# A change to a kernel

A Trainium2 kernel in Tile. Each change is traced through the code before it is run; then its result is given, and at the end why.

## The inputs

From the reference program:

~~~python
D_MODEL = 1024
BATCH = 1
SEQ = 512
DEPTH = 1
D_INNER = 2 * D_MODEL
SSD_HEAD_DIM = 64
SSD_HEADS = D_INNER // SSD_HEAD_DIM
SSD_GROUPS = 4
SSD_HEADS_PER_GROUP = SSD_HEADS // SSD_GROUPS
SSD_STATE = 128
CONV_WIDTH = 4
CHUNK = 128
XBC_WIDTH = D_INNER + 2 * SSD_GROUPS * SSD_STATE
DT_MIN = 0.001
DT_MAX = 0.1
POOL_WINDOWS = (2, 4, 8, 16)
POOL_GROUPS = len(POOL_WINDOWS)
POOL_WIDTH = D_MODEL
POOL_GROUP_WIDTH = POOL_WIDTH // POOL_GROUPS
N_BRANCHES = 2
D_FF = 4 * D_MODEL
N_MOD = 6
NORM_EPS = 1e-5
IN_SPLITS = (D_INNER,
             D_INNER + XBC_WIDTH,
             D_INNER + XBC_WIDTH + SSD_HEADS,
             D_INNER + XBC_WIDTH + SSD_HEADS + POOL_WIDTH)
IN_COLS = IN_SPLITS[-1] + N_BRANCHES * D_MODEL
DEPTH_2 = 2
CHUNK_2 = 64
N_META = 16
Q_BLOCK = 128
N_A = max(1, DEPTH_2 // 2)
N_B = DEPTH_2 - N_A
N_HEADS = 8
A_HEAD_DIM = D_MODEL // N_HEADS
A_KV_HEADS = 2
IDX_HEADS = 8
IDX_DIM = 64
TOPK_MAX = 256
A_Q = N_HEADS * A_HEAD_DIM
D_FF_2 = 2816
def setup_inputs(seed=0):
    out = dict(first_inputs(seed))
    for name, value in second_inputs(seed + 1).items():
        if name != "x":
            out[name + "_2"] = value
    return out
def setup_inputs(seed=0):
    import zlib
    import numpy as np
    out = dict(_drawn_inputs(seed))
    spreads = {}
    factors = {'conv_b': 6.65,
     'qn_a_2': 8.0,
     'kn_a_2': 8.0,
     'kn_b_2': 7.225,
     'qn_b_2': 8.0,
     'lam_q1_2': 64.0,
     'lam_k1_2': 64.0,
     'lam_q2_2': 8.0,
     'lam_k2_2': 5.276,
     'conv_b_2': 5.967,
     'subln_b_2': 2.734}
    for name, (base, spread) in spreads.items():
        noise = np.random.default_rng([zlib.crc32(name.encode()), seed]).standard_normal(out[name].shape)
        drawn = base * np.exp(spread * noise) if base else spread * noise
        out[name] = __import__('jax').numpy.asarray(drawn.astype(out[name].dtype))
    for name, factor in factors.items():
        out[name] = (out[name] * factor).astype(out[name].dtype)
    return out
~~~

## The kernel

This version passes the check below. Parts that the changes do not touch are left out, as marked.

~~~python
import math
import numpy as np
import concourse.bass as bass
import concourse.tile as tile
from concourse import mybir
from concourse.masks import make_identity
F32 = mybir.dt.float32
F32R = mybir.dt.float32r
AF = mybir.ActivationFunctionType
ALU = mybir.AluOpType
ADD, SUB, MUL, MAX = ALU.add, ALU.subtract, ALU.mult, ALU.max
D = 1024
S = 512
META = 16
T = S + META
TB = 528
KD = D // 128
NEG = -1e30
GONE = -3e38
CHUNKS = 4
FF2 = 2816
NT2 = FF2 // 128
LAM_INIT = 0.8 - 0.6 * math.exp(-0.3)
BUCKET_EDGES = (8, 12, 16, 23, 32, 46, 64, 91)
KPARTS = (8, 8, 6)
# ... lines 26 to 31 stand in the diff
HB, METAS = 4, (3, 5, 7)
LATE, BEGUN, MORE = 8 // (KD - HB), 2, 6
MAKE = 0
ENDP = 0
SCORES, FILL_S, TOP_S = (8, 2, 2, 2, 2), 0.5, 0
N0, SUM1, ROW1, F = 2, 3, 6, 3
POOL = 71
ZQ = 3
SQ = {0: lambda k: None, 1: lambda k: k.pol, 2: lambda k: k.dve}
# ... lines 41 to 56 left out
def _buckets():
    i = np.arange(128)[:, None]
    u = np.arange(TB)[None, :]
# ... lines 60 to 64 left out
def _prep(I):
# ... lines 66 to 68 left out
    A["xT"] = xT.reshape(KD, 128, S)
# ... lines 70 to 72 left out
    w = I["w_in"][0]
# ... lines 74 to 76 left out
    A["w_in"] = _w_tiles(np.concatenate(
        [dt, dt, dt, dt, g[:, :640], xbc[:, di:], xbc[:, :di], g[:, 640:], u, z], axis=1))
    A["w_bs"] = _w_tiles(I["w_branch_ssd"][0])
    A["pool_w"] = np.concatenate([_w_tiles(I["pool_w"][0, i]) for i in range(4)], axis=0)
    A["w_bp"] = _w_tiles(I["w_branch_pool"][0])
    A["w_out"] = _w_tiles(I["w_out"][0])
# ... lines 83 to 99 left out
    A["bias"] = I["rel_table_2"][_buckets()].transpose(2, 0, 1)
    cols, n = [], 0
    def vec(name, a):
        nonlocal n
        VEC[name] = (n, a.shape[1])
        cols.append(a)
# ... lines 106 to 138 left out
class Weights:
# ... lines 140 to 158 left out
    def scale(self, n):
        k = self.k
        for i in range(self.scaled, n):
            if len(self.plan[i]) == 3:
# ... lines 163 to 165 left out
                (k.dve if kt < KD else k.pol)(w3, w3, gain[:, :, None].to_broadcast([128, kt, n_ // kt]), MUL)
# ... lines 167 to 181 left out
    def get(self, key):
        i = self.used
        assert self.plan[i][0] == key, (self.plan[i][0], key)
        self.used += 1
        self.make(i + 1)
        self.load()
        return self.ready.pop(i)
    def prefetch(self):
        self.make(self.used + self.SPLIT)
        self.load()
class K:
# ... lines 193 to 198 left out
    def t(self, dt=F32, name="t", n=TB):
        x = self.pool.tile([128, TB], dt, name=name, tag="t")
        return x[:, :n] if n != TB else x
    def dve(self, out, in0, in1, op):
        self.nc.vector.tensor_tensor(out, in0, in1, op=op)
    def pol(self, out, in0, in1, op):
        self.nc.gpsimd.tensor_tensor(out, in0, in1, op=op)
    def ts(self, out, x, a, b, op0, op1=None):
        if op1 is None:
            self.nc.vector.tensor_scalar(out, x, a, b, op0=op0)
        else:
            self.nc.vector.tensor_scalar(out, x, a, b, op0=op0, op1=op1)
    def act(self, out, x, f=AF.Identity, **k):
        self.nc.scalar.activation(out, x, f, **k)
    def mm(self, out, a, b, start=True, stop=True):
        self.nc.tensor.matmul(out, a, b, start=start, stop=stop)
    def stt(self, out, in0, scalar, in1, op0, op1, **k):
        self.nc.vector.scalar_tensor_tensor(out, in0, scalar, in1, op0=op0, op1=op1, **k)
    def lo(self, out, x, hi, eng=None):
        (eng or self.nc.vector).tensor_tensor(out, x, hi.bitcast(F32), op=SUB)
    def split(self, x, n=TB, name="a", eng=None):
# ... lines 220 to 231 left out
    def gemm(self, name, i, xs, segs, hooks=None, k0=0, k1=None, hold=False):
        K_ = len(xs)
        k1 = K_ if k1 is None else k1
        for k in range(k0, k1):
            if k % 8 == 0 and (name, i, k) not in self.open:
                self.open[name, i, k] = self.W.get((name, i, k))
            if hooks and k in hooks:
                hooks[k]()
            unit = self.open[name, i, k - k % 8]
            hi, lo = (u[:, (k % 8) * 128:(k % 8) * 128 + 128] for u in unit)
            xh, xl = xs[k]
            for j, (w, x) in enumerate(((hi, xh), (hi, xl), (lo, xh))):
                for ps, sl in segs:
                    self.mm(ps, w, x[:, sl], k == 0 and j == 0, k == K_ - 1 and j == 2)
            if not hold and (k % 8 == 7 or k == K_ - 1):
                del self.open[name, i, k - k % 8]
                self.W.prefetch()
# ... lines 249 to 252 left out
    def mm1(self, name, i, xs, hooks=None):
        ps = self.psum.tile([128, 512], F32, name="mm", tag="mm", bufs=3)
        self.gemm(name, i, xs, [(ps, slice(0, S))], hooks)
        return ps
    def split_bank(self, n, name="mm"):
# ... lines 258 to 266 left out
    def col_sums(self, acc, cols):
        ps = self.sm("ssp")
        for j, c in enumerate(cols):
            self.mm(ps[:, j:j + 1], acc[:, c:c + 128], self.ones[:, 0:1])
        return ps[:, :len(cols)]
    def rsqrt(self, out, x, n_feat, eps):
        self.act(out, x, AF.Sqrt, bias=self.eps[eps][:out.shape[0]], scale=1.0 / n_feat)
        self.nc.vector.reciprocal(out, out)
    def sqrt_table(self):
        x = self.small.tile([128, 1], F32, name="warm", tag="warm")
        self.act(x, self.ones[:, 0:1], AF.Sqrt)
    def exp_table(self):
        x = self.small.tile([128, 1], F32, name="warm", tag="warm")
        self.act(x, self.ones[:, 0:1], AF.Exp)
# ... lines 281 to 286 left out
        (eng or self.nc.vector).tensor_tensor(acc, acc, sq, op=ADD)
        return acc
    def plan(self):
        A, p = self.A, []
        u = lambda name, i, src=None: p.extend(self.units(name, i, A[name][i] if src is None else src))
        for k in range(KD):
            p.append((("w_in0", k), A["w_in"][0:6, :, k, :].rearrange("m p c -> p m c")))
# ... lines 294 to 304 stand in the diff
            for m in range(16):
                u("w_up", 16 * half + m)
            for m in range(KD):
                u(f"w_down", (m, half), A["w_down"][m][:, 16 * half:16 * half + 16, :])
        for i in range(5):
            u("w_ia", i)
        for j in range(3):
            p.append((("w_va", j), A["w_va"][:, 3 * j:min(3 * j + 3, KD), :].rearrange("p k n -> p (k n)")))
# ... lines 313 to 318 left out
        head = lambda name, i, g: p.append(self.units(name, i, A[name][i])[0] + (lambda: g(0, 8),))
        head("w_kb", 0, kvg)
        for i in range(8):
# ... lines 322 to 324 left out
            if i % 2 == 0:
                for j in range(2):
                    p.append((("w_vb", i // 2, j), A["w_vb"][i // 2][j].rearrange("p k n -> p (k n)"),
# ... lines 328 to 330 left out
        for m in range(KD):
            p.append((("w_ob", m), A["w_ob"][m][:, 0:HB, :].rearrange("p k c -> p (k c)")))
        for m in range(0, KD, LATE):
            p.append((("w_ob2", m), A["w_ob"][m:m + LATE, :, HB:KD, :].rearrange("m p k c -> p m (k c)")))
# ... lines 335 to 344 left out
    def build(self):
        tc, nc = self.tc, self.nc
        with tc.tile_pool(name="consts", bufs=1) as self.consts, \
                tc.tile_pool(name="small", bufs=3) as self.small, \
                tc.tile_pool(name="wp", bufs=4) as self.wp, \
                tc.tile_pool(name="pool", bufs=POOL) as self.pool, \
                tc.tile_pool(name="dram", bufs=1, space=bass.MemoryType.DRAM) as self.dram, \
# ... lines 352 to 362 left out
            self.W = Weights(self, self.plan())
            self.block2(*self.block1())
    def mod_steps(self, j0, j1):
# ... lines 366 to 372 left out
        def step(i, by=None):
            c = self.cs[:, 512 * (i % 2):512 * (i % 2) + 512]
            total = self.modp[:, 2 * j0 + i:2 * j0 + i + 1]
            if by == "pool":
                self.pol(pieces[i], pieces[i], c, MUL)
# ... lines 378 to 401 left out
    def rows1(self, r):
        ps = self.sm("rb")
        for j, c in enumerate(self.TOK4):
            self.mm(ps[:, c:c + 128], r[:, j:j + 1].to_broadcast([128, 128]), self.ident)
        return ps
    def rtok(self, acc, n_feat, eps=1e-5):
        ps = self.col_sums(acc, self.TOK4)
        r = self.small.tile([128, 8], F32, name="rtok", tag="rtok")
        self.rsqrt(r[:, :4], ps, n_feat, eps)
        return r
    def block1(self):
        nc, A, v, t, stt, dve, act = self.nc, self.A, self.v, self.t, self.stt, self.dve, self.act
        with self.tc.tile_pool(name="psum1", bufs=1, space=bass.MemoryType.PSUM) as self.psum, \
                self.tc.tile_pool(name="b1", bufs=1) as b1:
            self.banks, self.b1 = False, b1
            self.cs = b1.tile([128, 1024], F32, name="cs")
            self.junk = [t(mybir.dt.bfloat16, "junk", 512) for _ in range(2)]
            self.mod = b1.tile([128, 48], F32, name="mod")
            self.modp = b1.tile([128, 96], F32, name="modp")
            nc.sync.dma_start(self.cs, A["c"].partition_broadcast(128))
            xs = []
            for k in range(KD):
                x = t(F32, "x", S)
                nc.sync.dma_start(x, A["xT"][k])
                xs.append(x)
            nc.sync.dma_start(self.vecs, A["vecs"])
            la, sa, _, n = self.mod_steps(8, 16)
            lb, sb, _, _ = self.mod_steps(0, 8)
# ... lines 430 to 433 left out
            for k in range(self.W.RAW):
                ada(k)
                self.W.load(k + 1)
            ada(self.W.RAW)
            make_identity(nc, self.ident)
            for i in range(2):
# ... lines 440 to 442 left out
                self.ts(self.cs[:, q], self.cs[:, q], 0.5, None, MUL)
                stt(self.cs[:, q], th, 1.0, self.cs[:, q], ADD, MUL)
            nc.scalar.preload_act_table_set(LN_EXP)
            ps, rs = self.sm("ssp"), t(F32, "rs", S)
            acc = None
            for k in range(KD):
                acc = self.add_square(acc, xs[k])
                if k % 4 == 3:
                    self.mm(ps, self.ones, acc, k == 3, k == KD - 1)
                    acc = None
            act(rs, ps, AF.Ln, bias=self.eps[1e-5], scale=1.0 / D)
            act(rs, rs, AF.Exp, scale=-0.5)
            am = b1.tile([128, 8], F32, name="am")
            P = [self.psum.tile([128, 512], F32, name=tag, tag=tag, bufs=3 if tag == "mm" else 1)
                 for tag in ("mm", "mm", "mm", "yd", "yo", "st")]
            h = [(t(F32R, "hh", S), t(F32R, "hl", S)) for _ in range(KD)]
            def dots(k):
                if k:
                    sb(2 * k + 1, "pool")
                sa(2 * k)
                yield
                sb(2 * k + 1, "act" if k else None)
                sa(2 * k + 1)
                sb(2 * k)
# ... lines 467 to 470 left out
            for _ in dots(0):
                self.W.make(1)
            for k in range(KD):
                if k + self.W.RAW + 1 < KD:
                    ada(k + self.W.RAW + 1)
# ... lines 476 to 478 left out
                act(h[k][0], x, bias=b)
                ahead = dots(k + 1) if k < KD - 1 else iter(())
                next(ahead, None)
                self.stt(h[k][1], x, b, h[k][0].bitcast(F32), ADD, SUB)
                self.W.make(k + 2)
                for _ in ahead:
                    pass
                hi, lo = self.W.get(("w_in0", k))
                for j, ps in enumerate(P):
                    c = slice(128 * j, 128 * j + 128)
                    for i, (w, y) in enumerate(((hi, h[k][0]), (hi, h[k][1]), (lo, h[k][0]))):
                        self.mm(ps, w[:, c], y, k == 0 and i == 0, k == KD - 1 and i == 2)
                if k == 3:
                    self.consts1(b1)
            self.W.prefetch()
            self.P = P
            mix, gm = self.mixer(h, b1)
            self.tail1(mix, gm, b1)
            hs, acc1, acc2, hg = self.mlp1()
        return hs, acc1, acc2, hg
    def shifted(self, h, x, b):
        self.act(h[0], x, bias=b)
        self.stt(h[1], x, b, h[0].bitcast(F32), ADD, SUB)
    def consts1(self, b1):
        nc = self.nc
        o = VEC["cw0"][0]
        self.cwh = b1.tile([128, 120], F32, name="cwh")
# ... lines 506 to 514 stand in the diff
    def softplus_scan(self, ps):
        nc, stt, dve, ts = self.nc, self.stt, self.dve, self.ts
        x, e, z, p = [self.t(F32, f"dt{i}", 128) for i in range(4)]
        a, acs = self.t(F32, "a", 128), self.t(F32, "acs", 128)
        self.act(self.acol, self.v("a_log"), AF.Exp)
        for c in range(CHUNKS):
            q = slice(32 * c, 32 * c + 32)
            ts(x[q], ps[q, 128 * c:128 * c + 128], self.v("dt_bias")[q], None, ADD)
        stt(e, x, -1.0, x, MUL, MAX)
        self.act(e, e, AF.Exp, scale=-1.0)
        def first():
            ts(z, e, 2.0, None, ADD)
# ... lines 527 to 529 left out
            ts(p, e, 1.0 / 17, None, MUL)
# ... lines 531 to 533 left out
        def third():
            stt(z, p, 1.0, z, ADD, MUL)
            ts(x, x, 0.0, None, MAX)
            stt(x, z, 2.0, x, MUL, ADD)
            ts(a, x, self.acol, -1.0, MUL, MUL)
            nc.vector.tensor_tensor_scan(acs, self.ones, a, 0.0, op0=MUL, op1=ADD)
            self.acs_d = self.dram.tile([128, 128], F32, name="acs_d")
            nc.sync.dma_start(self.acs_d, acs)
        def fourth():
# ... lines 543 to 551 stand in the diff
        w = lambda j: self.cwh[:, 24 * j + i:24 * j + i + 1]
        c, th, y = self.t(F32, "cv", S), self.t(F32, "th", S), self.t(F32, "xbc", S)
        self.act(c, ps, bias=w(4), scale=w(3))
        for j in (1, 2, 3):
            stt(c[:, j:], ps[:, :S - j], w(3 - j), c[:, j:], MUL, ADD)
        self.act(th, c, AF.Tanh)
        stt(y, th, 1.0, c, ADD, MUL)
        return y
    def ssd_load(self, c, g):
        t, nc = self.t, self.nc
        cc = 32 * c + 8 * g
        flat = self.acs_d.rearrange("h l -> (h l)")
        u = {"c": c, "g": g, "cc": cc, "tok": slice(128 * c, 128 * c + 128), "E": []}
        for i in range(2):
            e = t(F32, "E", 512)
            r0 = (cc + 4 * i) * 128
            nc.sync.dma_start(e, flat[r0:r0 + 512].partition_broadcast(128))
            u["E"].append(e)
        if c:
            u["ea"] = t(F32, "ea", 512)
            for hh in range(2):
                src = bass.AP(tensor=flat.tensor, offset=flat.offset + (cc + hh) * 128,
# ... lines 574 to 576 left out
    @staticmethod
    def h3(x, n=8):
        return x.rearrange("p (h l) -> p h l", h=n)
    def ssd_in(self, u):
        nc, h3 = self.nc, self.h3
        c, g, cc, tok = u["c"], u["g"], u["cc"], u["tok"]
        B, C, X = self.xbc[g], self.xbc[4 + g], self.xbc[8 + 4 * g:12 + 4 * g]
# ... lines 584 to 590 stand in the diff
        for i in range(4):
            nc.tensor.transpose(tp[:, 128 * i:128 * i + 128], X[i][:, tok], self.ident)
        dec = self.small.tile([128, 16], F32, name="dec", tag="dec")
        for i, e in enumerate(u["E"]):
            lst = h3(e, 4)[:, :, 127:128].rearrange("p h l -> p (h l)")
            self.dve(dec[:, 4 * i:4 * i + 4], lst, self.acs_tok[:, cc + 4 * i:cc + 4 * i + 4], SUB)
            nc.vector.tensor_copy(dec[:, 8 + 4 * i:12 + 4 * i], lst)
        self.act(dec, dec, AF.Exp)
# ... lines 599 to 609 stand in the diff
            nc.scalar.copy(bt, sb[:, 128:256])
            u["bt"] = bt
            u["xw"] = self.t(F32, "xw", 512)
            self.pol(h3(u["xw"]), h3(u["xdt"]), dec[:, 0:8, None].to_broadcast([128, 8, 64]), MUL)
        if c:
            self.act(u["ea"], u["ea"], AF.Exp)
    def ssd_mask(self, u):
        for e in u["E"]:
            self.dve(self.h3(e, 4), self.h3(e, 4), u["sc"][:, None, :].to_broadcast([128, 4, 128]), MUL)
    def ssd_out(self, u):
        c, g, E, xdt = u["c"], u["g"], u["E"], u["xdt"]
        yd = u["yd"] = self.psum.tile([128, 512], F32, name="yd", tag="yd")
        if c:
            yo = u["yo"] = self.psum.tile([128, 512], F32, name="yo", tag="yo")
            for i in range(4):
                self.mm(yo[:, 128 * i:128 * i + 128], self.state[g][:, 128 * i:128 * i + 128],
                        self.xbc[4 + g][:, u["tok"]])
        for h in range(8):
            self.mm(yd[64 * (h % 2):64 * (h % 2) + 64, 128 * (h // 2):128 * (h // 2) + 128],
                    xdt[:, 64 * h:64 * h + 64], E[h // 4][:, 128 * (h % 4):128 * (h % 4) + 128])
        if c < CHUNKS - 1:
            st = u["st"] = self.psum.tile([128, 512], F32, name="st", tag="st")
            self.mm(st, u["bt"], u["xw"])
    def ssd_end(self, u):
        c, g, h3 = u["c"], u["g"], self.h3
# ... lines 635 to 640 left out
        if c == 0:
            self.state[g] = self.t(F32, "state", 512)
            self.nc.scalar.copy(self.state[g], u["st"])
        elif c < CHUNKS - 1:
            s = self.state[g]
            self.pol(h3(s), h3(s), u["dec"][:, 8:16, None].to_broadcast([128, 8, 64]), MUL)
            self.dve(s, s, u["st"], ADD)
    def ssd_add(self, u):
        for i in range(4):
            n = 4 * u["g"] + i
            X = self.xbc[8 + n][:, u["tok"]]
            self.stt(X, X, self.v("d_skip", n), u["y"][:, 128 * i:128 * i + 128], MUL, ADD)
# ... lines 653 to 672 stand in the diff
        res = []
        for m in range(2):
            ps = self.psum.tile([128, 512], F32, name="mm", tag="mm", bufs=3)
            for k in range(2):
                c = slice(((gi % 2) * 4 + 2 * m + k) * 128, ((gi % 2) * 4 + 2 * m + k) * 128 + 128)
                for j, (w, x) in enumerate(((0, 0), (0, 1), (1, 0))):
                    self.mm(ps, unit[w][:, c], ps_[k][x], k == 0 and j == 0, k == 1 and j == 2)
            sc = self.v("pool_scale", 2 * gi + m)
            hi, lo = self.t(F32R, "yph", S), self.t(F32R, "ypl", S)
            self.act(hi, ps, scale=sc)
            self.stt(lo, ps, sc, hi.bitcast(F32), MUL, SUB)
            res.append((hi, lo))
        return res
    def mixer(self, h, b1):
        nc, t, stt, dve, act = self.nc, self.t, self.stt, self.dve, self.act
        self.softplus_scan(self.P[0])
        gates = []
        def gate(ps):
            th = t(F32, "gate", S)
            act(th, ps, AF.Tanh, scale=0.5)
            gates.append(th)
# ... lines 694 to 696 left out
        for i in range(24):
            if i == 22:
                self.ssd_in(U[0])
                self.ssd_mask(U[0])
            self.xbc.append(self.conv_silu(self.mm1("w_in", 6 + i, h), i))
            self.run()
            if i == 14:
                U = [self.ssd_load(0, 0)]
            if i == 18:
                U.append(self.ssd_load(0, 1))
# ... lines 707 to 715 stand in the diff
            else:
                pool_in(U_ORDER[i - 11])
            if i < 14:
                U.append(self.ssd_load(*divmod(i + 2, 4)))
            if i < 15:
                self.ssd_in(U[i + 1])
            self.ssd_out(U[i])
            self.ssd_end(U[i])
            if i < 15:
# ... lines 725 to 752 stand in the diff
        def rows(g):
            rr[g] = self.rows1(rr[g])
        def norm(g, *tiles):
            for i in tiles:
                n, y = 4 * g + i, self.xbc[8 + 4 * g + i]
                stt(y, y, self.v("ssd_norm", n), rr[g], MUL, MUL)
                yn[n] = t(F32R, "yh", S), t(F32R, "yl", S)
                nc.scalar.copy(yn[n][0], y)
            for i in tiles:
                n = 4 * g + i
                self.lo(yn[n][1], self.xbc[8 + n], yn[n][0])
        def z_tile(n, ps):
            y = self.xbc[8 + n]
            th = t(F32, "zt", S)
# ... lines 767 to 788 stand in the diff
                hooks = {1: lambda: sums(g - 1), 7: lambda: rows(g - 1)}
            z_tile(n, self.mm1("w_in", 49 + n, h, hooks))
            if g and i:
                norm(g - 1, *((), (0,), (1, 2), (3,))[i])
        mix, P = [], {}
        self.sqrt_table()
        def bs(m, k0, k1, hooks=None):
            if m not in P:
                P[m] = self.psum.tile([128, 512], F32, name="mm", tag="mm", bufs=3)
            self.gemm("w_bs", m, yn, [(P[m], slice(0, S))], hooks, k0, k1)
        for m in range(KD):
            if m == 0:
# ... lines 801 to 804 left out
                self.W.make(self.W.used + 2)
# ... lines 806 to 811 left out
            self.pol(gs[m], gs[m], gp[m], ADD)
            mix.append(self.split(gs[m], S, "m"))
            self.run(3)
        gm = b1.tile([128, 8], F32, name="gm")
        self.ts(gm, self.mod[:, 16:24], 0.5, None, MUL)
        return mix, gm
    def tail1(self, mix, gm, b1):
        nc, A, v, t, stt, dve, act = self.nc, self.A, self.v, self.t, self.stt, self.dve, self.act
        acc, xs, xa = None, [], []
        for m in range(KD):
            x = t(F32, "x", S)
            nc.sync.dma_start(x, A["xT"][m])
            xs.append(x)
        self.run(len(self.side))
        af = b1.tile([128, 8], F32, name="af")
        stt(af, self.mod[:, 32:40], 1.0, v("norm_mlp", 0, 8), ADD, MUL)
        self.sqrt_table()
        h = [(t(F32R, "hh", S), t(F32R, "hl", S)) for _ in range(KD)]
        rb, R, P = {}, {}, {}
        half = lambda f: slice(256 * f, 256 * f + 256)
        def add(m, ps, c):
            nonlocal acc
            x = xs[m][:, c]
            stt(x, ps, gm[:, m:m + 1], x, MUL, ADD)
            sq = t(F32, "sq", S) if acc is None else t(F32, "sq", x.shape[1])
            act(sq if acc is not None else sq[:, c], x, AF.Square)
            if acc is None:
                acc = sq
            else:
                dve(acc[:, c], acc[:, c], sq, ADD)
            if len(xa) == m:
                xa.append(t(F32, "xa", S))
            self.ts(xa[m][:, c], x, af[:, m:m + 1], None, MUL)
        def sums(f):
            R[f] = self.small.tile([128, 8], F32, name="rtok", tag="rtok")
            self.rsqrt(R[f][:, :2], self.col_sums(acc, self.TOK4[2 * f:2 * f + 2]), D, 1e-5)
        def rows(f):
            rb[f] = self.sm("rb")
            for j in range(2):
                self.mm(rb[f][:, 128 * j:128 * j + 128], R[f][:, j:j + 1].to_broadcast([128, 128]), self.ident)
        def norm(f, tiles):
            c = half(f)
            low = None
            for k in tiles:
                x, b = xa[k][:, c], self.mod[:, 24 + k:25 + k]
                dve(x, x, rb[f][:, :256], MUL)
                act(h[k][0][:, c], x, bias=b)
                if low:
                    stt(*low)
                low = h[k][1][:, c], x, b, h[k][0][:, c].bitcast(F32), ADD, SUB
            stt(*low)
        everything = slice(0, S)
        for m in range(KD - 2):
            ps = self.mm1("w_out", m, mix)
            add(m, ps, everything)
        ends = (KD - 2, KD - 1)
        for f in range(2):
            for m in ends:
                if not f:
                    P[m] = self.psum.tile([128, 512], F32, name="mm", tag="mm", bufs=3)
# ... lines 872 to 876 left out
                self.gemm("w_out", m, mix, [(P[m][:, half(f)], half(f))], hooks, hold=not f)
                if not f or m == ends[0]:
                    add(m, P[m][:, half(f)], half(f))
            self.W.make(self.W.used + 2)
        norm(0, range(N0))
        self.W.make(self.W.used + 3)
        add(ends[1], P[ends[1]][:, half(1)], half(1))
        norm(0, range(N0, KD))
        self.up = []
        U = [self.psum.tile([128, 512], F32, name=x, tag=x, bufs=3 if x == "mm" else 1)
             for x in ("mm", "mm", "mm", "yd")[:F]]
# ... lines 888 to 902 left out
    def mlp1(self):
        nc, A, v, t, stt, dve, act = self.nc, self.A, self.v, self.t, self.stt, self.dve, self.act
        xs, h = self.xs, self.h
        for half in range(2):
            us = []
            for m in range(16):
                ps = self.mm1("w_up", half * 16 + m, h) if half or m >= len(self.up) else self.up[m]
                r, u = t(F32, "r", S), t(F32, "u", S)
                hi, lo = t(F32R, "uh", S), t(F32R, "ul", S)
# ... lines 912 to 915 left out
                us.append((hi, lo))
# ... lines 917 to 919 left out
            for m in range(KD):
                ps = self.mm1("w_down", (m, half), us)
                stt(xs[m], ps, self.mod[:, 40 + m:41 + m], xs[m], MUL, ADD)
                if half:
                    fin.add(m, xs[m])
        return fin.state()
    def gain(self, x, name, m):
# ... lines 927 to 929 left out
        self.stt(lo, x, g, hi.bitcast(F32), MUL, SUB)
        return hi, lo
    def rows2(self, r, evac):
        ps = self.sm("rows"), self.sm("rows")
        for j, c in enumerate(COLS):
            n = 16 if j == 0 else 128
            o = ps[0][:, c:c + n] if j < 4 else ps[1][:, 0:n]
            self.mm(o, r[:, j:j + 1].to_broadcast([128, 128]), self.ident[:, :n])
        evac(slice(0, 400), ps[0][:, 0:400])
        evac(slice(400, T), ps[1][:, 0:128])
    def rows_pair(self, r, h, evac):
        ps = self.sm("rows"), self.sm("rows")
        for j, c in enumerate(COLS):
            n = 16 if j == 0 else 128
            o = ps[0][:, c:c + n] if j < 4 else ps[1][:, 0:n]
            for i in range(2):
                self.mm(o[64 * i:64 * i + 64], r[:, j, h + i:h + i + 1].to_broadcast([128, 64]),
# ... lines 947 to 949 left out
    class Norm:
        def __init__(self, k, acc):
            self.k, self.acc = k, acc
        def rsqrt(self, out, sums):
            k = self.k
            k.act(out, sums, AF.Ln, bias=k.eps[1e-6], scale=1.0 / D)
        def one(self):
            k = self.k
            rb = self.rb = k.t(F32, "rb")
            for i in range(2):
                c = slice(264 * i, 264 * i + 264)
                ps = k.sm("nb")[:, 0:264]
                k.mm(ps, k.ones, self.acc[:, c])
                self.rsqrt(rb[:, c], ps)
            k.act(rb, rb, AF.Exp, scale=-0.5)
        def tokens(self):
            k = self.k
            self.r = k.small.tile([128, 8], F32, name="rtok", tag="rtok")
            self.rsqrt(self.r[:, :5], k.col_sums(self.acc, COLS))
            k.act(self.r[:, :5], self.r[:, :5], AF.Exp, scale=-0.5)
        def hooks(self):
            return {6: self.one}
    class FirstNorm(Norm):
        def __init__(self, k, acc1, acc2, hs):
            self.k, self.acc1, self.acc2, self.hs = k, acc1, acc2, hs
        def one(self):
            k = self.k
            r1 = self.r1 = k.small.tile([128, 8], F32, name="r1", tag="r1", bufs=1)
            m = k.small.tile([128, 8], F32, name="r2", tag="r2", bufs=1)
            self.r = k.small.tile([128, 8], F32, name="rtok", tag="rtok")
# ... lines 980 to 992 left out
        def first(self, i):
# ... lines 994 to 997 left out
            for x in self.hs[3 * i:3 * i + 3]:
                k.pol(x, x, self.rb1, MUL)
    def block2(self, hs, acc1, acc2, hg):
        nc = self.nc
        with self.tc.tile_pool(name="b2", bufs=1) as c, \
                self.tc.tile_pool(name="psum2", bufs=1, space=bass.MemoryType.PSUM) as self.psum:
            self.b2 = c
            self.halves = c.tile([128, 128], F32, name="halves")
            self.sum_all, self.sum_halves = [
                {F32: x, F32R: c.tile([128, 128], F32R, name=f"sums{i}")} for i, x in enumerate((self.ones, self.halves))]
# ... lines 1008 to 1017 left out
            nc.gpsimd.memset(self.halves, 0.0)
            for q in (slice(0, 64), slice(64, 128)):
                nc.gpsimd.memset(self.halves[q, q], 1.0)
            nc.vector.tensor_copy(self.sum_halves[F32R], self.halves)
# ... lines 1022 to 1026 left out
    def finish(self, hs, gains, start=0):
        st = {"acc": None, "hg": []}
        def add(m):
            st["acc"] = self.add_square(st["acc"], hs[m])
            if gains == "none":
                st["hg"].append(self.split(hs[m], T, "h"))
            elif gains:
                st["hg"].append(self.gain(hs[m], gains, m))
        return st, add
    def ffn(self, l, hs, norm, hg):
        nc, A, v, t, stt, dve, act = self.nc, self.A, self.v, self.t, self.stt, self.dve, self.act
        c0 = 12 if l else 0
        N = T - c0
        st, add = self.finish(hs, None if l else "none")
        k0, hooks = 0, norm.hooks()
        for part, n in enumerate(KPARTS):
            cs = []
            def conv(ps, i):
# ... lines 1045 to 1047 left out
                act(x, u, bias=v(f"fb{l}", i), scale=w(2))
# ... lines 1049 to 1051 left out
            for j in range(k0, k0 + n):
                cv = []
                for i in (2 * j, 2 * j + 1):
                    ps = self.mm2(f"w_up2_{l}", i, hg, c0, T, hooks)
                    hooks = None
                    cv.append(conv(ps, i))
# ... lines 1058 to 1060 left out
                cs.append(self.split(cv[0], N, "c"))
# ... lines 1062 to 1071 left out
            for m in range(KD):
                down(m, n - 1 if m < 2 else 0, n)
                if l == 0:
                    self.evac(hs[m], P.pop(m), hs[m], ADD)
                    if last:
                        add(m)
# ... lines 1078 to 1085 left out
    def logits(self, terms, L):
        parts = [(slice(0, L), self.sm("lg")[:, :L])] if L <= 512 else self.split_bank(L, "lg")
        for c, ps in parts:
            for j, (q, k) in enumerate(terms):
                self.mm(ps, q, k[:, c], j == 0, j == len(terms) - 1)
# ... lines 1091 to 1106 left out
    def head_sums(self, sq, ones, dim):
        f = self.t(F32, "hf")
        for c in self.HALVES:
            S_ = self.sm("hs")[:, 0:264]
            for y in sq:
                self.mm(S_, ones[y.dtype], y[:, c], y is sq[0], y is sq[-1])
            self.act(f[:, c], S_, AF.Ln, bias=self.eps[1e-6], scale=1.0 / dim)
        self.act(f, f, AF.Exp, scale=-0.5)
        return f
    def head_end(self, x, f, col):
        if col is None:
            (self.pol if ENDP else self.dve)(x, x, f, MUL)
        else:
            self.stt(x, x, col, f, MUL, MUL)
    def head_tiles(self, tiles, first, xs, norm, ones, dim, done, by, when, after=None):
# ... lines 1122 to 1132 left out
        for key, name, i, col in tiles:
            if not name:
                for n, _ in enumerate(key(i)):
# ... lines 1136 to 1140 left out
                continue
            x = self.t(F32, "hd")
            late = None
            for half, c in enumerate(self.HALVES):
                ps = self.sm("hq")[:, :264]
                for k in range(0, KD, 2):
# ... lines 1147 to 1150 left out
                    if 4 * half + k // 2 == MAKE:
                        self.W.make(self.W.used + 2)
# ... lines 1153 to 1165 left out
    def pair_keys(self, x, eng=None):
        Y = [self.t(F32R, "kx"), self.t(F32R, "kx")]
        for y, p, q in zip(Y, self.PARTS, self.PARTS[::-1]):
# ... lines 1169 to 1171 left out
    def query_slots(self, n):
        self.zq = [[self.t(F32R, "qz") for _ in range(2)] for _ in range(n)]
        for Z in self.zq:
            for z, q in zip(Z, self.PARTS[::-1]):
                self.nc.gpsimd.memset(z[q].bitcast(F32), 0.0)
    def pair_queries(self, x, slot, eng=None):
        Z, Q = self.zq[slot], [self.t(F32R, "qx"), self.t(F32R, "qx")]
        for z, y, p, q in zip(Z, Q, self.PARTS, self.PARTS[::-1]):
# ... lines 1180 to 1185 left out
    def load_bias(self, src):
        b = self.t(F32, "bias")
        self.nc.sync.dma_start(b, src)
        return b
    def layer_a(self, hs, norm, hg):
        nc, A, v, t, stt, dve, act = self.nc, self.A, self.v, self.t, self.stt, self.dve, self.act
        self.bias = [self.load_bias(A["bias"][h]) for h in range(8)]
        self.bias_d = self.dram.tile([8, 128, TB], F32, name="bias_d")
        self.query_slots(4)
        qi, hooks = [], norm.hooks()
        for i in range(5):
# ... lines 1197 to 1199 left out
            qi.append(self.pair_queries(x, i, nc.gpsimd) if i < 4 else self.pair_keys(x))
        ki, r = qi.pop(), norm.r
        wu = [self.W.get(("w_va", j)) for j in range(3)]
        vt, sel, topk = {}, {}, []
        def values(j):
            c, ps = COLS[j], self.sm("tg")
            for k in range(KD):
                hi, lo = (u[:, 264 * (k % 3):264 * (k % 3) + 264] for u in wu[k // 3])
                for s, (x, y) in enumerate(((hg[k][0], hi), (hg[k][1], hi), (hg[k][0], lo))):
                    self.mm(ps[:, :264], x[:, c:c + 128], y, k == 0 and s == 0, k == KD - 1 and s == 2)
            if j == ORDER[1]:
                self.W.make(self.W.used + 1)
            for h in range(2 * j, min(2 * j + 2, 8)):
                b = self.bias[h]
                act(b, b, scale=-1.0)
                nc.gpsimd.memset(b[0:64, 464:T], -NEG)
                nc.sync.dma_start(self.bias_d[h], b)
                nc.gpsimd.tensor_copy(self.bias0[0:16, 16 * h:16 * h + 16], self.bias[h][0:16, 400:416])
# ... lines 1218 to 1346 left out
        self.bias = [None] * 8
# ... lines 1348 to 1354 left out
    def attn_out(self, name, ao, hs, gains, P):
        st, add = self.finish(hs, gains)
# ... lines 1357 to 1374 left out
        self.act(x, x, AF.Exp, bias=least, scale=-1.0, accum_out=total)
# ... lines 1376 to 1388 left out
    def turn(self, u):
        nc, b, p = self.nc, u["b"], u["p"]
        tp = self.sm("tp")
# ... lines 1392 to 1407 left out
    def meta_steps(self, heads, maps, combine, out):
# ... lines 1409 to 1435 left out
        def turn():
            tp, p = self.sm("mt"), d["x"][0]
# ... lines 1438 to 1456 left out
    def layer_b(self, hs, norm, hx):
        nc, A, v, t, stt, dve, act = self.nc, self.A, self.v, self.t, self.stt, self.dve, self.act
# ... lines 1459 to 1505 left out
        def stat():
            return self.small.tile([128, 16], F32, name="sn", tag="sn", bufs=6)
# ... lines 1508 to 1515 left out
        def turn_o(o, n, w=4):
            tp = self.sm("ot")
# ... lines 1518 to 1624 left out
        def early():
            for m in range(KD):
                unit = None
                for i, c in list(enumerate(self.HALVES))[::-1]:
                    for k in range(0, HB, 2):
                        while not set(range(k + 2)) <= ready[1] or not i and not set(range(k + 2)) <= ready[0]:
                            yield False
                        unit = unit or self.W.get(("w_ob", m))
# ... lines 1633 to 1671 left out
        st, add = self.finish(hs, "ln_ffn1")
        unit = begun[0]
        for m in range(KD):
            if m and m % LATE == 0:
                unit = self.W.get(("w_ob2", m))
# ... lines 1677 to 1686 left out
class Entry:
# ... lines 1688 to 1694 left out
    def add(self, m, x):
        k, y = self.k, self.hs[m]
        self.acc1 = k.add_square(self.acc1, x, k.nc.gpsimd)
        k.ts(y[:, META:T], x, k.v("norm_final", m), None, MUL)
        self.acc2 = k.add_square(self.acc2, y, k.nc.gpsimd)
        self.hg.append(k.gain(y, "ln_attn0", m))
    def state(self):
# ... lines 1702 to 1714 left out
~~~

## The check

Each version is built for the chip and then run in the instruction-level simulator with its race detector on. The run must end, and the outputs must be finite and agree with the reference within bounds. A version can fail by a data race, a semaphore race, a deadlock, NaN or inf, wrong values, a read of memory that it has not written, or a refusal by the build. The simulator fills memory that was never written with NaN and refuses most reads of bytes that still belong to an earlier tile. Tile gives a tile its slot at its first write; tiles of one tag take their slots in the order in which the code first writes them, while other ready work may be reordered; a deadlock over slots is found when the kernel is built.

## Change 1, to the kernel above

~~~diff
--- before.py
+++ after.py
@@ -26,6 +26,9 @@
 LAG_A = (2, 4, 6)
 LAG_B = (2, 4, 6)
 U_ORDER = (6, 7, 4, 5, 2, 3, 0, 1)
+POOLED = {13: 3, 15: 2}
+POOL_Z = (-1, 3, 2, -2, 1, 0, -3)
+Z_FIRST = -min(POOL_Z)
 AHEAD = 5
 HS = 5
 MDELAY = 0
@@ -294,11 +297,12 @@
         for i in list(range(6, 41)) + [41 + i for i in U_ORDER]:
             u("w_in", i)
         pw = lambda i: p.append((("pool_w", i), A["pool_w"][4 * i:4 * i + 4].rearrange("m p k c -> p m (k c)")))
-        pw(1)
-        u("w_in", 49)
-        u("w_in", 50)
-        pw(0)
-        for n, r in (("w_bp", range(8)), ("w_in", range(51, 65)), ("w_bs", range(8)), ("w_out", range(8))):
+        for x in POOL_Z:
+            if x in (3, 1):
+                pw(x // 2)
+            elif x < 0:
+                u("w_in", 48 - x)
+        for n, r in (("w_bp", range(8)), ("w_in", range(49 + Z_FIRST, 65)), ("w_bs", range(8)), ("w_out", range(8))):
             for i in r:
                 u(n, i)
         for half in range(2):
@@ -506,9 +510,9 @@
         self.ts(self.cwh, self.vecs[:, o:o + 120], 0.5, None, MUL)
         self.acol = b1.tile([128, 1], F32, name="acol")
         self.maskT = b1.tile([128, 128], F32, name="maskT")
-        nc.gpsimd.memset(self.maskT, 0.0)
+        nc.gpsimd.memset(self.maskT, 1.0)
         nc.gpsimd.affine_select(self.maskT, self.maskT, pattern=[[1, 128]], compare_op=ALU.is_ge,
-                                fill=NEG, base=0, channel_multiplier=-1)
+                                fill=0.0, base=0, channel_multiplier=-1)
         self.inv = b1.tile([128, 16], F32, name="inv")
         for i in range(16):
             nc.gpsimd.memset(self.inv[:, i:i + 1], 1.0 / (i + 1))
@@ -543,9 +547,10 @@
             tp = self.sm("tp")
             nc.tensor.transpose(tp[:, 0:128], acs, self.ident)
             nc.tensor.transpose(tp[:, 128:256], x, self.ident)
-            tok = self.b1.tile([128, 256], F32, name="dttok")
-            nc.vector.tensor_copy(tok, tp[:, 0:256])
-            self.acs_tok, self.dt_tok = tok[:, 0:128], tok[:, 128:256]
+            tok = self.b1.tile([128, 384], F32, name="dttok")
+            nc.vector.tensor_copy(tok[:, 0:256], tp[:, 0:256])
+            ts(tok[:, 256:384], tp[:, 0:128], -1.0, None, MUL)
+            self.acs_tok, self.dt_tok, self.less_tok = tok[:, 0:128], tok[:, 128:256], tok[:, 256:384]
         self.side += [first, second, third, lambda: None, fourth]
     def conv_silu(self, ps, i):
         stt = self.stt
@@ -584,7 +589,7 @@
         last = c == CHUNKS - 1
         sb = self.sm("scb")
         u["sc"] = sb[:, 0:128]
-        self.mm(u["sc"], B[:, tok], C[:, tok])
+        self.mm(sb[:, 384:512], B[:, tok], C[:, tok])
         if not last:
             nc.tensor.transpose(sb[:, 128:256], B[:, tok], self.ident)
         tp = self.sm("tp")
@@ -599,11 +604,14 @@
         u["xdt"] = self.t(F32, "xdt", 512)
         self.dve(h3(u["xdt"]), h3(tp), self.dt_tok[:, cc:cc + 8, None].to_broadcast([128, 8, 64]), MUL)
         for i, e in enumerate(u["E"]):
+            own = self.acs_tok[:, cc + 4 * i:cc + 4 * i + 4, None].to_broadcast([128, 4, 128])
+            self.dve(h3(e, 4), h3(e, 4), own, ALU.min)
+        self.dve(u["sc"], sb[:, 384:512], self.maskT, MUL)
+        for i, e in enumerate(u["E"]):
             for h in range(4):
                 k = cc + 4 * i + h
                 eh = e[:, 128 * h:128 * h + 128]
-                self.stt(eh, eh, self.acs_tok[:, k:k + 1], self.maskT, SUB, ADD)
-            self.act(e, e, AF.Exp)
+                self.act(eh, eh, AF.Exp, bias=self.less_tok[:, k:k + 1])
         u["dec"] = dec
         if not last:
             bt = self.b1.tile([128, 128], F32, name="bt", tag="bt", bufs=2)
@@ -653,20 +661,16 @@
     def pooled(self, gi, *us):
         stt, dve, t = self.stt, self.dve, self.t
         win = 2 << gi
-        out = []
-        for u, add in zip(us, (dve, self.pol)):
+        res = []
+        for u in us:
             w, n = u, 1
             while n < win:
                 w2 = t(F32, "pw")
-                add(w2[:, 2 * n - 1:], w[:, 2 * n - 1:], w[:, n - 1:TB - n], ADD)
+                dve(w2[:, 2 * n - 1:], w[:, 2 * n - 1:], w[:, n - 1:TB - n], ADD)
                 w, n = w2, 2 * n
-            out.append((u, w))
-        res = []
-        for u, w in out:
-            p, f = t(F32, "pp", S), self.small.tile([128, 16], F32, name="pf", tag="pf")
+            stt(w[:, 16:15 + win], w[:, 16:15 + win], float(win), self.inv[:, :win - 1], MUL, MUL)
+            p = t(F32, "pp", S)
             stt(p, w[:, 16:], 1.0 / win, u[:, 16:], MUL, SUB)
-            dve(f[:, :win - 1], w[:, 16:15 + win], self.inv[:, :win - 1], MUL)
-            dve(p[:, :win - 1], f[:, :win - 1], u[:, 16:15 + win], SUB)
             res.append(p)
         return res
     def pool_mix(self, gi, ps_, unit):
@@ -707,9 +711,10 @@
         us = {}
         def pool_in(i, hooks=None):
             u = us[i] = t(F32, "u")
-            nc.gpsimd.memset(u[:, 0:16], 0.0)
+            nc.vector.memset(u[:, 0:16], 0.0)
             nc.scalar.copy(u[:, 16:], self.mm1("w_in", 41 + i, h, hooks))
-        self.state = {}
+        self.state, halves = {}, {}
+        pooled = lambda gi: self.pooled(gi, us[2 * gi], us[2 * gi + 1])
         for i in range(16):
             if i < 11:
                 gate(self.mm1("w_in", 30 + i, h))
@@ -725,28 +730,21 @@
                 self.ssd_mask(U[i + 1])
             self.ssd_add(U[i])
             U[i] = None
+            if i in POOLED:
+                halves[POOLED[i]] = pooled(POOLED[i])
         gs, gp = gates[:8], gates[8:]
         self.mods_side(16, 24)
         self.mods_side(24, 40)
         yp = [None] * 8
-        pooled = lambda gi: self.pooled(gi, us[2 * gi], us[2 * gi + 1])
         parts = lambda ps: [self.split(p, S, "p") for p in ps]
-        halves = {}
         def prepare(*groups):
             for gi in groups:
                 halves[gi] = parts(halves[gi])
-        halves[3] = pooled(3)
-        pool_in(U_ORDER[5])
-        halves[2] = pooled(2)
-        pool_in(U_ORDER[6], {4: lambda: prepare(3)})
+        pool_in(U_ORDER[5], {4: lambda: prepare(3)})
+        pool_in(U_ORDER[6], {4: lambda: prepare(2)})
         halves[1] = pooled(1)
-        pool_in(U_ORDER[7], {4: lambda: prepare(2)})
-        unit = self.W.get(("pool_w", 1))
-        for gi in (3, 2):
-            yp[2 * gi:2 * gi + 2] = self.pool_mix(gi, halves[gi], unit)
-            if gi == 3:
-                halves[0] = pooled(0)
-        self.W.prefetch()
+        pool_in(U_ORDER[7], {4: lambda: prepare(1)})
+        halves[0] = pooled(0)
         yn, accs, rr = [None] * 16, {}, {}
         def sums(g):
             rr[g] = self.rtok(accs[g], 512)
@@ -767,22 +765,21 @@
             act(th, ps, AF.Tanh, scale=0.5)
             stt(th, th, 1.0, ps, ADD, MUL)
             stt(y, th, 0.5, y, MUL, MUL)
-            if n != 1:
-                squares(n)
-        def squares(n):
             accs[n // 4] = self.add_square(accs.get(n // 4), self.xbc[8 + n], nc.gpsimd)
-        z_tile(0, self.mm1("w_in", 49, h, {4: lambda: prepare(1, 0)}))
-        z_tile(1, self.mm1("w_in", 50, h))
-        unit = self.W.get(("pool_w", 0))
-        for gi in (1, 0):
-            yp[2 * gi:2 * gi + 2] = self.pool_mix(gi, halves[gi], unit)
-        squares(1)
-        self.W.prefetch()
+        for x in POOL_Z:
+            if x >= 0:
+                if x in (3, 1):
+                    unit = self.W.get(("pool_w", x // 2))
+                yp[2 * x:2 * x + 2] = self.pool_mix(x, halves[x], unit)
+                if x in (2, 0):
+                    self.W.prefetch()
+                continue
+            z_tile(-1 - x, self.mm1("w_in", 48 - x, h, {4: lambda: prepare(0)} if x == -1 else None))
         for m in range(KD):
             ps = self.mm1("w_bp", m, yp)
             stt(gp[m], gp[m], 1.0, ps, ADD, MUL)
             self.run(3)
-        for n in range(2, 16):
+        for n in range(Z_FIRST, 16):
             g, i = divmod(n, 4)
             hooks = {}
             if g and i == 1:
~~~

### Trace

1. The diff, hunk by hunk.
- Constants: `POOLED = {13: 3, 15: 2}`, `POOL_Z = (-1, 3, 2, -2, 1, 0, -3)`, `Z_FIRST = 3`.
- `plan`: weight order built from `POOL_Z`; the later `w_in` range becomes 52..64.
- `consts1`: `maskT` (SBUF, b1) becomes 1/0 in place of 0/NEG.
- `fourth`: `dttok` grows to [128, 384]; new `less_tok` = -acs, read from PSUM `tp`.
- `ssd_in`, first: the score matmul writes `sb[:, 384:512]` of the PSUM tile "scb".
- `ssd_in`, second: a `min` on each E tile, a masked product into `u["sc"] = sb[:, 0:128]`, eight Exp activations with a bias pointer.
- `pooled`: all adds on VectorE, in-place scaling of `w[:, 16:15 + win]`, tag "pf" gone; tag "t".
- `pool_in`: memset moves to VectorE; `halves` and `pooled` are defined earlier.
- Loop tail: `pooled(3)` at i = 13, `pooled(2)` at i = 15; hooks and order of `prepare` change.
- z and pool loop: driven by `POOL_Z`; last loop starts at n = 3.

2. Does the plan match the gets? The plan after the `U_ORDER` tiles: x = -1 gives w_in 49; 3 gives pool_w 1; 2 nothing; -2 gives w_in 50; 1 gives pool_w 0; 0 nothing; -3 gives w_in 51; then w_bp 0..7, then w_in 52..64. The mixer gets w_in 49 (`z_tile(0)`), pool_w 1, w_in 50 (`z_tile(1)`), pool_w 0, w_in 51 (`z_tile(2)`), w_bp, then `49 + n` for n = 3..15, which is 52..64. The assert in `get` holds. `prefetch` follows x = 2 and x = 0, after the last use of each unit.

3. Is every `us` tile written before `pooled` reads it? In the loop, i = 11..15 call `pool_in(U_ORDER[0..4])` = 6, 7, 4, 5, 2. `pooled(3)` at i = 13 needs 6 and 7, written at 11 and 12. `pooled(2)` at i = 15 needs 4 and 5, written at 13 and 14. After the loop come 3, then 0, then `pooled(1)` on 2 and 3; then 1, then `pooled(0)` on 0 and 1. Each `prepare` runs once, after its `pooled`: 3, 2, 1 in the `pool_in` hooks, 0 in the hook of w_in 49, ahead of `pool_mix(0)`. All eight `yp` exist before `w_bp`.

4. Squares and norms. `z_tile(0..2)` add into `accs[0]`, n = 3 (g = 0, i = 3) completes it, and `sums(0)` is hooked at n = 5. `yn` is untouched by the reorder. Closed by `if g and i == 1`.

5. `pooled` arithmetic. For win = 4: n = 1 writes columns 1.., n = 2 writes columns 3.. from `w[:, 1:526]`, which is written. For win = 16 the last step writes 15.. from `w[:, 15:]` and `w[:, 7:520]`, and the step before wrote 7 onward. `w[:, 16:]` is always valid. The scaling gives w·win/(i+1) on the first win-1 tokens, and `p` = that/win - u = w/(i+1) - u, the old value. Since win ≥ 2, `w` is a fresh "pw" tile, so `u` is not overwritten. Operands are all SBUF from partition 0.

6. Mask. `affine_select` keeps the input where column - partition ≥ 0, so `maskT[s, l]` = 1 for l ≥ s and 0 elsewhere. It is written at k = 3 of `block1`, long before the first `ssd_in`.

7. Decay values. `acs` is a running sum of negative terms, so it does not rise along l. E holds `acs[l]` on every partition s, and `own` is `acs[s]`. For l ≥ s, min gives `acs[l]` and the Exp yields exp(acs[l] - acs[s]), as before. For l < s, min gives `acs[s]`, exp(0) = 1, finite, and the zero in the masked score removes it. `dec` reads column 127 of E before the `min` in program order, and Tile orders that read before the write. `less_tok` is written in `fourth` beside `acs_tok`, from `tp` with one PSUM input; indices reach cc + 7 = 127 at c = 3, g = 3, inside 128 columns. A [128, 1] SBUF bias is legal for ScalarE.

8. The PSUM tile `sb`. It is one bank of 512 fp32 columns: 0:128 masked score, 128:256 transposed B, 384:512 raw score. The matmul writes 384:512 with `start=True`; the transpose that follows clears the bank's bits again. The Trainium skill, "PSUM — Partial Sum Buffer", states that this clears bits and not data, and nothing accumulates here, so the raw score survives. `self.dve(u["sc"], sb[:, 384:512], self.maskT, MUL)` has one PSUM input, one SBUF input and an fp32 PSUM output, which that page allows for VectorE. `ssd_mask` reads `u["sc"]` after this write, again as its only PSUM input, giving score·mask·decay, the old product.

9. Bank conflicts on `sb`. New pairs in this bank: the TensorE transpose into 128:256 against the VectorE read and write, and the ScalarE copy `nc.scalar.copy(bt, sb[:, 128:256])` against the VectorE write. The same page warns that different columns of one bank still collide. All these accesses are to one tile, and Tile serializes any two engines on one bank within a tile. The chain is matmul, transpose, VectorE product, ScalarE copy, then `ssd_mask` on VectorE, in program order and without a cycle. The body of `sm` is left out; the printed `rows1` and `ssd_in` use 512 columns of such tiles.

10. Slots of tag "t" (71). Can the earlier `pooled` exhaust them? At the end of i = 13, live tiles include `h` 16, X 16, B and C up to 8, gates 16, `us` 3, state up to 4, and the SSD tiles of U[14] and U[15]. At c = 3 the B and C tiles of groups 0 and 1 are finished, leaving 4, and states 0 and 1 have had their last read, leaving 2: 16 + 16 + 4 + 16 + 3 + 2 = 57. U[14] holds E, E, ea, xdt and U[15] holds E, E, ea: 64. `pooled(3)` now handles one tile at a time and needs two "pw", or one "pw" and "pp": 66, and `us[6]` frees when its `p` is written. At i = 15 all SSD tiles, B, C and states are finished: 48 + `us` 3 + "pp" 2 + 2 = 55. During i = 14 the count is about 57 - 2 + 2 + 1 + 7 + y. All stay under 71. Lines of `ssd_end` and `mods_side` are left out, so the count is approximate.

11. Peak after the loop. With `h` 16, X 16, gates 16, the splits of four groups are 16 tiles, 64 at w_in 49, plus `p` tiles 2, "zt" and a square: about 68. `pool_mix(3)` writes hi and lo for m = 0 (2 more) while its four inputs live until the m = 1 matmuls, which need only an "mm" slot. The `p` tiles are freed by then, so the count is near 67 to 69, and those matmuls free four slots whatever VectorE waits on. Tight, with no cycle seen in the printed lines.

12. Space and neighbours. b1 grows 512 bytes per partition; tag "pf" (3 small slots) goes. The total cannot be formed. The VectorE memset of `u[:, 0:16]` sits between SSD operations that start at partition 0; removed GpSimd adds carried only Tile's own waits.

13. Weighing. Order of weights, values and operand legality all close. The riskiest new access is the VectorE write into `sb[:, 0:128]` beside TensorE and ScalarE users of the bank, closed by all of them lying in the single tile `sb = self.sm("scb")`. The residual risks are a slot deadlock near 69 of 71 and SBUF space. The version is expected to pass.

Verdict before the run: it passes the check (chance of passing: 77 in 100).

### Result

The version passed the check. It also gave the right result on a Trainium2 chip.

## Why change 1 passed

A near version produced NaN or inf:

~~~text
NonfiniteError: dt.float32@E_1204_set:[[528, 128], [1, 128]]_acted has 21 nonfinite elements, 0.128173828125%
~~~

From that version to this one:

~~~diff
--- before.py
+++ after.py
@@ -604,4 +604,7 @@
         u["xdt"] = self.t(F32, "xdt", 512)
         self.dve(h3(u["xdt"]), h3(tp), self.dt_tok[:, cc:cc + 8, None].to_broadcast([128, 8, 64]), MUL)
+        for i, e in enumerate(u["E"]):
+            own = self.acs_tok[:, cc + 4 * i:cc + 4 * i + 4, None].to_broadcast([128, 4, 128])
+            self.dve(h3(e, 4), h3(e, 4), own, ALU.min)
         self.dve(u["sc"], sb[:, 384:512], self.maskT, MUL)
         for i, e in enumerate(u["E"]):
@@ -621,5 +624,5 @@
     def ssd_mask(self, u):
         for e in u["E"]:
-            self.stt(self.h3(e, 4), self.h3(e, 4), 1.0, u["sc"][:, None, :].to_broadcast([128, 4, 128]), ALU.min, MUL)
+            self.dve(self.h3(e, 4), self.h3(e, 4), u["sc"][:, None, :].to_broadcast([128, 4, 128]), MUL)
     def ssd_out(self, u):
         c, g, E, xdt = u["c"], u["g"], u["E"], u["xdt"]
~~~

The change moves the causal mask from before the exponential to after it. The old `stt` added `maskT`, which was `NEG` for l < s and 0 elsewhere, so Exp saw no positive argument. The new `self.act(eh, eh, AF.Exp, bias=self.less_tok[:, k:k + 1])` computes exp(E - acs[s]) over the whole 128 × 128 block. `acs` falls along l, so for l < s the raw argument acs[l] - acs[s] is positive and can overflow fp32.

The line that keeps it right is `self.dve(h3(e, 4), h3(e, 4), own, ALU.min)`, issued before the Exp: the argument is at most 0 and the result at most 1.

The near version lacks that loop and clamps later, with `1.0` and `ALU.min` in `ssd_mask`. Its message names `E_1204` after an activation on 128 × 128 elements, the shape of `eh`, with 21 nonfinite values (21 / 16384 = 0.128%). The added loop lowers E only where l < s, so those are the entries that overflowed.

The rule comes from the message: a nonfinite activation output fails the run even if a later instruction would clamp it. The bound comes from the code. On a chip, min(inf, 1.0) times the zero mask might still give 0; not run. This version also ran right on the chip.

The trace in hindsight. The forecast was right. Step 7 decided it: "min gives `acs[s]`, exp(0) = 1, finite" is the line the near version lacked.

Step 10 miscounts: "B and C tiles of groups 0 and 1 are finished, leaving 4". At the end of i = 13 (group 1 of chunk 3) the last reader of B2, the score matmul in `ssd_in(U[14])`, has already been issued, so only B3, C2 and C3 have later readers: 3. Its sum for i = 14 counts 7 SSD tiles, but `ssd_in(U[15])` makes an eighth, `xdt`, before `ssd_out(U[14])`. Steps 10 and 11 also leave out the two `self.junk` tiles, which `block1` takes from the same tag "t"; how long they live stands in left-out lines. The pass shows that 71 slots are enough.

Steps 9 to 12 rested on left-out lines (`sm`, `ssd_end`, `split`, pool sizes). The pass settles the doubts over "t" slots, SBUF space and the accesses to `sb`.

To carry over. When a mask moves from an added `NEG` before an Exp to a multiplied 0/1 after it, check the Exp argument on the masked entries: it must be bounded before the activation, since a clamp afterwards leaves inf in the activation's output.
